# A change to a kernel

A Trainium2 kernel in Tile. Each change is traced through the code before it is run; then its result is given, and at the end why.

## The inputs

From the reference program:

~~~python
D_MODEL = 1024
BATCH = 1
SEQ = 1024
DEPTH = 1
N_META = 16
CHUNK = 128
META_PAD = (-N_META) % CHUNK
RET_HEADS = 8
RET_DK = 64
RET_DV = 128
RET_QK_W = RET_HEADS * RET_DK
RET_V_W = RET_HEADS * RET_DV
MLA_HEADS = 8
MLA_Q_RANK = 384
MLA_KV_RANK = 256
MLA_NOPE = 64
MLA_ROPE = 32
MLA_DV = 64
MLA_QK = MLA_NOPE + MLA_ROPE
D_FF = ((-(-8 * D_MODEL // 3) + 255) // 256) * 256
ROPE_BASE = 10000.0
RMS_EPS = 1e-6
GN_EPS = 1e-5
SPLIT_SIZES = (RET_QK_W, RET_QK_W, RET_V_W, RET_V_W, MLA_Q_RANK, MLA_KV_RANK, MLA_ROPE, D_MODEL, D_MODEL)
SPLIT_IDX = tuple(int(s) for s in np.cumsum(SPLIT_SIZES)[:-1])
D_IN = int(sum(SPLIT_SIZES))
kernel_name = "hybrid_retention_mla_gated_encoder"
_drawn_inputs = setup_inputs
def setup_inputs(seed: int = 0) -> dict:
    key = jax.random.key(seed)
    ks = jax.random.split(key, 24)
    f32 = jnp.float32
    def nrm(k, shape, fan_in):
        return jax.random.normal(k, shape, f32) * (fan_in ** -0.5)
    def gain(k, shape):
        return 1.0 + 0.02 * jax.random.normal(k, shape, f32)
    h_idx = jnp.arange(RET_HEADS, dtype=f32)
    gamma = 1.0 - 2.0 ** (-5.0 - h_idx)
    decay_base = jnp.log(-jnp.log(gamma))
    return {
        'x': jax.random.normal(ks[0], (BATCH, SEQ, D_MODEL), f32),
        'meta_tokens': jax.random.normal(ks[1], (N_META, D_MODEL), f32),
        'norm_mix_w': gain(ks[2], (DEPTH, D_MODEL)),
        'w_in': nrm(ks[3], (DEPTH, D_MODEL, D_IN), D_MODEL),
        'ret_decay_fwd': decay_base[None] + 0.05 * jax.random.normal(ks[4], (DEPTH, RET_HEADS), f32),
        'ret_decay_bwd': decay_base[None] + 0.05 * jax.random.normal(ks[5], (DEPTH, RET_HEADS), f32),
        'ret_gn_w': gain(ks[6], (DEPTH, RET_V_W)),
        'w_ret_out': nrm(ks[7], (DEPTH, RET_V_W, D_MODEL), RET_V_W),
        'mla_q_norm_w': gain(ks[8], (DEPTH, MLA_Q_RANK)),
        'w_uq': nrm(ks[9], (DEPTH, MLA_Q_RANK, MLA_HEADS * MLA_QK), MLA_Q_RANK),
        'mla_kv_norm_w': gain(ks[10], (DEPTH, MLA_KV_RANK)),
        'w_uk': nrm(ks[11], (DEPTH, MLA_KV_RANK, MLA_HEADS * MLA_NOPE), MLA_KV_RANK),
        'w_uv': nrm(ks[12], (DEPTH, MLA_KV_RANK, MLA_HEADS * MLA_DV), MLA_KV_RANK),
        'w_mla_out': nrm(ks[13], (DEPTH, MLA_HEADS * MLA_DV, D_MODEL), MLA_HEADS * MLA_DV),
        'w_o': nrm(ks[14], (DEPTH, D_MODEL, D_MODEL), D_MODEL),
        'norm_ffn_w': gain(ks[15], (DEPTH, D_MODEL)),
        'w_ffn_gate': nrm(ks[16], (DEPTH, D_MODEL, D_FF), D_MODEL),
        'w_ffn_up': nrm(ks[17], (DEPTH, D_MODEL, D_FF), D_MODEL),
        'w_ffn_down': nrm(ks[18], (DEPTH, D_FF, D_MODEL), D_FF),
        'norm_final_w': gain(ks[19], (D_MODEL,)),
    }
def setup_inputs(seed=0):
    import zlib
    import numpy as np
    out = dict(_drawn_inputs(seed))
    spreads = {}
    factors = {'norm_mix_w': 3.718,
     'ret_gn_w': 7.971,
     'mla_q_norm_w': 8.0,
     'mla_kv_norm_w': 8.0,
     'norm_ffn_w': 12.805,
     'norm_final_w': 8.057}
    for name, (base, spread) in spreads.items():
        noise = np.random.default_rng([zlib.crc32(name.encode()), seed]).standard_normal(out[name].shape)
        drawn = base * np.exp(spread * noise) if base else spread * noise
        out[name] = __import__('jax').numpy.asarray(drawn.astype(out[name].dtype))
    for name, factor in factors.items():
        out[name] = (out[name] * factor).astype(out[name].dtype)
    return out
~~~

## The kernel

This version passes the check below.

~~~python
from contextlib import ExitStack
import numpy as np
import concourse.bass as bass
import concourse.tile as tile
from concourse import mybir
from concourse.masks import make_identity
F32 = mybir.dt.float32
F32R = mybir.dt.float32r
AF = mybir.ActivationFunctionType
ALU = mybir.AluOpType
AX = mybir.AxisListType
PSUM = bass.MemoryType.PSUM
DRAM = bass.MemoryType.DRAM
P = 128
D = 1024
S = 1024
NM = 16
L = S + NM
H = 8
DFF = 2816
NF = DFF // P
KT = D // P
NB = S // P
EPS = 1e-6
GN_EPS = 1e-5
RCH = ((0, 512), (512, 512))
ACH = ((0, 348), (348, 346), (694, 346))
FG = ((0, 6), (6, 6), (12, 5), (17, 5))
C_MIX, C_FFN, C_FIN, C_GN, C_QN, C_KVN = 0, 8, 16, 24, 32, 35
NCOL = 37
def build(nc, tc, A, out, stop=None, dbg=None):
    top = ExitStack()
    pe, act, dve, pool = nc.tensor, nc.scalar, nc.vector, nc.gpsimd
    count = [0]
    def mk(pl, shape, tag, dt=F32):
        count[0] += 1
        return pl.tile(list(shape), dt, tag=tag, name=f"{tag}_{count[0]}")
    def sb(ctx, name, bufs=1, side=None, space=None):
        kw = {"reuse_waits": "tile"}
        if side:
            kw["side"] = side
        if space is not None:
            kw["space"] = space
            if space == DRAM:
                kw = {"space": space}
        return ctx.enter_context(tc.tile_pool(name=name, bufs=bufs, **kw))
    load = nc.sync.dma_start
    store = nc.sync.dma_start
    def f(t):
        return t.bitcast(F32)
    cp = sb(top, "const")
    dram = sb(top, "scratch", space=DRAM)
    ident = mk(cp, (P, P), "ident")
    make_identity(nc, ident)
    ones = mk(cp, (P, 1), "ones")
    pool.memset(ones, 1.0)
    eps_c = mk(cp, (P, 1), "eps")
    pool.memset(eps_c, EPS)
    gneps_c = mk(cp, (P, 1), "gneps")
    pool.memset(gneps_c, GN_EPS)
    cols = mk(cp, (P, NCOL), "cols")
    load(cols, A["cols"])
    rstd = mk(cp, (P, NB + 1), "rstd")
    rst2 = mk(cp, (P, NB + 1), "rst2")
    z_d = mk(dram, (H, P, S), "z_d")
    r_d = mk(dram, (KT, P, S), "r_d")
    s_d = mk(dram, (KT, P, S), "s_d")
    o_d = mk(dram, (4, P, S), "o_d")
    l_d = mk(dram, (H, NB, P), "l_d")
    def column(c):
        return cols[:, c : c + 1]
    def weights(pl, src, n, tag="w"):
        raw = mk(pl, (P, n), tag + "r")
        load(raw, src)
        hi = mk(pl, (P, n), tag + "h", F32R)
        lo = mk(pl, (P, n), tag + "l", F32R)
        act.copy(hi, raw)
        dve.tensor_sub(lo, raw, f(hi))
        return hi, lo
    def mm3(ps, sh, sl, mh, ml, start, stop):
        pe.matmul(ps, sh, mh, start=start, stop=False)
        pe.matmul(ps, sh, ml, start=False, stop=False)
        pe.matmul(ps, sl, mh, start=False, stop=stop)
    def gemm(ps, w, xs, kt, lo, n):
        wh, wl = w
        for k in range(kt):
            ks = slice(k * P, (k + 1) * P)
            xh, xl = xs[k]
            mm3(ps, wh[:, ks], wl[:, ks], xh[:, lo : lo + n], xl[:, lo : lo + n], k == 0, k == kt - 1)
    def token_sums(ps, sq, lo, blocks):
        for b in blocks:
            n = P if b < NB else NM
            pe.matmul(ps[:n, b : b + 1], sq[:, b * P - lo : b * P - lo + n], ones, start=True, stop=True)
    def both(fn, blocks):
        fn(P, slice(blocks[0], min(blocks[-1] + 1, NB)))
        if blocks[-1] == NB:
            fn(NM, slice(NB, NB + 1))
    def spread(pspool, tag, dst, col, blocks, lo=0, engine=None):
        for g in range(0, len(blocks), 4):
            bl = blocks[g : g + 4]
            ps = mk(pspool, (P, 512), tag)
            w = 0
            for b in bl:
                n = P if b < NB else NM
                pe.matmul(ps[:, w : w + n], col[:n, b : b + 1].broadcast_to([n, P]), ident[:n, :n], start=True, stop=True)
                w += n
            s0 = bl[0] * P - lo
            act.copy(dst[:, s0 : s0 + w], ps[:, :w])
    right = ExitStack()
    with ExitStack() as c1:
        wp = sb(c1, "w1", 3)
        up = sb(c1, "u")
        rbp = sb(c1, "rb")
        pm = sb(c1, "ps_mm", 4, space=PSUM)
        pc = sb(c1, "ps_core", 1, space=PSUM)
        uh = [mk(up, (P, L), f"uh{k}", F32R) for k in range(KT)]
        ul = [mk(up, (P, L), f"ul{k}", F32R) for k in range(KT)]
        u = list(zip(uh, ul))
        rstd_b = mk(rbp, (P, L), "rstd_b")
        with ExitStack() as c2:
            tb = sb(c2, "tables")
            dec = mk(tb, (P, 2 * H), "dec")
            dmat = [mk(tb, (P, P), f"dmat{h}") for h in range(H)]
            tf = [mk(tb, (P, P), f"tf{p}") for p in range(4)]
            tbk = [mk(tb, (P, P), f"tbk{p}") for p in range(4)]
            kwf = mk(tb, (P, H), "kwf")
            kwb = mk(tb, (P, H), "kwb")
            kwm = mk(tb, (P, H), "kwm")
            gch = mk(tb, (P, H), "gch")
            cosf = mk(tb, (P, L), "cosf")
            sinf = mk(tb, (P, L), "sinf")
            c3 = ExitStack()
            cw = sb(c3, "start", 1)
            cw2 = sb(c3, "start2", 2)
            idx = mk(cw, (P, 4 * P + 3), "idx")
            def rv_weights(p):
                return [weights(wp, A["w_rv"][p, :, i * 1024 : (i + 1) * 1024], 1024) for i in range(2)]
            def rv_block(ps, w, b, ks, n):
                for k in ks:
                    wh, wl = w[k // 4]
                    c = slice((k % 4) * 256, (k % 4) * 256 + 256)
                    t = slice(b * P, b * P + n)
                    mm3(ps[:n, :256], uh[k][:, t], ul[k][:, t], wh[:, c], wl[:, c], k == 0, k == KT - 1)
            def rv_out(v, ps, b, n):
                act.mul(v[:n, b, :], ps[:n, :256], rstd[:n, b : b + 1])
            ssa = mk(cw, (P, L), "ssa")
            ssb = mk(cw, (P, L), "ssb")
            w_rv0 = None
            early = [mk(pm, (P, 512), "mm") for _ in range(4)]
            for k in range(KT):
                xk = mk(cw2, (P, L), "xk")
                load(xk, A["xT"][k])
                if k == 0:
                    w_rv0 = rv_weights(0)
                act.mul(uh[k], xk, column(C_MIX + k))
                dve.scalar_tensor_tensor(ul[k], xk, column(C_MIX + k), f(uh[k]), ALU.mult, ALU.subtract)
                acc = ssa if k % 2 == 0 else ssb
                if k < 2:
                    act.square(acc, xk)
                else:
                    sq = mk(cw2, (P, L), "sq")
                    act.square(sq, xk)
                    pool.tensor_add(acc, acc, sq)
                for b in range(4):
                    rv_block(early[b], w_rv0, b, [k], P)
            pool.tensor_add(ssa, ssa, ssb)
            ps = mk(pc, (P, 512), "tr")
            token_sums(ps, ssa, 0, range(NB + 1))
            def fin(n, bs):
                act.activation(rst2[:n, bs], ps[:n, bs], AF.Sqrt, bias=eps_c[:n], scale=1.0 / D)
                dve.reciprocal(rstd[:n, bs], rst2[:n, bs])
                dve.tensor_mul(rst2[:n, bs], rstd[:n, bs], rstd[:n, bs])
            both(fin, range(NB + 1))
            spread(pc, "u", rstd_b, rstd, list(range(NB + 1)))
            load(idx, A["idx"])
            load(dec, A["dec"].broadcast_to([P, 2 * H]))
            load(cosf, A["cR"])
            load(sinf, A["sR"])
            dve.tensor_mul(cosf, cosf, rstd_b)
            dve.tensor_mul(sinf, sinf, rstd_b)
            act.activation(dec, dec, AF.Exp)
            dve.tensor_scalar(dec, dec, -1.0, None, ALU.mult)
            ip, im = idx[:, 0:P], idx[:, P : 2 * P]
            rowf, rowb = idx[:, 2 * P : 3 * P], idx[:, 3 * P : 4 * P]
            for h in range(H):
                lf, lb = dec[:, h : h + 1], dec[:, H + h : H + h + 1]
                t = mk(cw2, (P, P), "dt")
                dve.tensor_scalar(t, ip, lf, None, ALU.mult)
                dve.scalar_tensor_tensor(t, im, lb, t, ALU.mult, ALU.add)
                act.activation(t, t, AF.Exp)
                dve.tensor_scalar(dmat[h], t, 0.125, None, ALU.mult)
                act.activation(kwf[:, h : h + 1], idx[:, 4 * P : 4 * P + 1], AF.Exp, scale=lf)
                act.activation(kwb[:, h : h + 1], idx[:, 4 * P + 1 : 4 * P + 2], AF.Exp, scale=lb)
                act.activation(kwm[:NM, h : h + 1], idx[:NM, 4 * P + 2 : 4 * P + 3], AF.Exp, scale=lf[:NM])
                hs = slice((h % 2) * 64, (h % 2) * 64 + 64)
                act.activation(tf[h // 2][hs], rowf[hs], AF.Exp, scale=lf[hs])
                act.activation(tbk[h // 2][hs], rowb[hs], AF.Exp, scale=lb[hs])
            act.activation(gch[0:64], dec[0:64, 0:H], AF.Exp, scale=float(P))
            act.activation(gch[64:128], dec[64:128, H : 2 * H], AF.Exp, scale=float(P))
            dve.tensor_scalar(kwf, kwf, 0.125, None, ALU.mult)
            dve.tensor_scalar(kwb, kwb, 0.125, None, ALU.mult)
            dve.tensor_scalar(kwm[:NM], kwm[:NM], 0.125, None, ALU.mult)
            c3.close()
            cw = sb(c2, "core", 1)
            cw2 = sb(c2, "core2", 2)
            def project_v(p):
                v = mk(cw2, (P, NB + 1, 256), "v")
                w = w_rv0 if p == 0 else rv_weights(p)
                for b in range(NB + 1):
                    n = P if b < NB else NM
                    if p == 0 and b < 4:
                        t = early[b]
                    else:
                        t = mk(pm, (P, 512), "mm")
                        rv_block(t, w, b, range(KT), n)
                    rv_out(v, t, b, n)
                return v
            def project_rope(m, dst, chunks):
                w = weights(wp, A["w_in"][m], D)
                for lo, n in chunks:
                    ps = mk(pm, (P, 512), "mm")
                    gemm(ps[:, :n], w, u, KT, lo, n)
                    sw = mk(cw2, (P, 512), "sw")
                    for a, b in ((0, 32), (32, 0), (64, 96), (96, 64)):
                        act.copy(sw[a : a + 32, :n], ps[b : b + 32, :n])
                    c = slice(lo, lo + n)
                    dve.tensor_mul(dst[:, c], ps[:, :n], cosf[:, c])
                    dve.tensor_mul(sw[:, :n], sw[:, :n], sinf[:, c])
                    pool.tensor_add(dst[:, c], dst[:, c], sw[:, :n])
            def project_gate(m, dst):
                w = weights(wp, A["w_in"][m], D)
                for lo, n in RCH:
                    ps = mk(pm, (P, 512), "mm")
                    gemm(ps, w, u, KT, lo, n)
                    t = mk(cw2, (P, 512), "sw")
                    dve.tensor_mul(t, ps, rstd_b[:, lo : lo + n])
                    act.activation(dst[:, lo : lo + n], t, AF.Silu)
            def core(p, v, rq, rk, sil):
                kw = mk(cw, (P, NB, 2, P), "kw")
                km = mk(cw, (P, 2, 64), "km")
                for g in range(2):
                    ps = mk(pc, (P, 4, P), "tr")
                    for c in range(4):
                        pe.transpose(ps[:, c, :], rk[:, (4 * g + c) * P : (4 * g + c + 1) * P], ident)
                    for h in range(2):
                        hh = 2 * p + h
                        src = ps[:, :, h * 64 : h * 64 + 64]
                        act.mul(kw[:, 4 * g : 4 * g + 4, h, 0:64], src, kwf[:, hh : hh + 1])
                        dve.tensor_scalar(kw[:, 4 * g : 4 * g + 4, h, 64:128], src, kwb[:, hh : hh + 1], None, ALU.mult)
                ps = mk(pc, (P, 4, P), "tr")
                pe.transpose(ps[:NM, 0, :], rk[:, S:L], ident)
                for h in range(2):
                    hh = 2 * p + h
                    act.mul(km[:NM, h, :], ps[:NM, 0, h * 64 : h * 64 + 64], kwm[:NM, hh : hh + 1])
                for h in range(2):
                    hh = 2 * p + h
                    hs = slice(h * 64, h * 64 + 64)
                    vs = slice(h * P, (h + 1) * P)
                    qw = mk(cw2, (P, NB, P), "qw")
                    rq3 = rq[hs].rearrange("p (c i) -> p c i", i=P)
                    pool.tensor_mul(qw[0:64], rq3, tf[p][hs].unsqueeze(1).broadcast_to([64, NB, P]))
                    pool.tensor_mul(qw[64:128], rq3, tbk[p][hs].unsqueeze(1).broadcast_to([64, NB, P]))
                    st = mk(cw2, (P, NB, P), "st")
                    um = mk(pc, (P, 4, P), "tr")
                    pe.matmul(um[:64, 0, :], km[:NM, h, :], v[:NM, NB, vs], start=True, stop=True)
                    act.copy(st[0:64, 0, :], um[:64, 0, :])
                    pool.memset(st[64:128, NB - 1, :], 0.0)
                    ups = [mk(pc, (P, 4, P), f"u{'' if g == 0 else 1}") for g in range(2)]
                    for c in range(NB):
                        pe.matmul(ups[c // 4][:, c % 4, :], kw[:, c, h, :], v[:, c, vs], start=True, stop=True)
                    g64f, g64b = gch[0:64, hh : hh + 1], gch[64:128, hh : hh + 1]
                    for c in range(NB - 1):
                        dve.scalar_tensor_tensor(
                            st[0:64, c + 1, :], st[0:64, c, :], g64f, ups[c // 4][0:64, c % 4, :], ALU.mult, ALU.add)
                        b = NB - 1 - c
                        dve.scalar_tensor_tensor(
                            st[64:128, b - 1, :], st[64:128, b, :], g64b, ups[b // 4][64:128, b % 4, :], ALU.mult, ALU.add)
                    for g in range(2):
                        sc = mk(pc, (P, 4, P), "tr")
                        for c in range(4):
                            t = slice((4 * g + c) * P, (4 * g + c + 1) * P)
                            pe.matmul(sc[:, c, :], rk[hs, t], rq[hs, t], start=True, stop=True)
                        a = mk(cw2, (P, 4, P), "a")
                        dve.tensor_mul(a, sc, dmat[hh].unsqueeze(1).broadcast_to([P, 4, P]))
                        y = mk(pc, (P, 4, P), "y")
                        for c in range(4):
                            b = 4 * g + c
                            pe.matmul(y[:, c, :], a[:, c, :], v[:, b, vs], start=True, stop=False)
                            pe.matmul(y[:, c, :], qw[:, b, :], st[:, b, :], start=False, stop=True)
                        bn = mk(cw2, (P, 4, 6), "bn")
                        mv = mk(cw2, (P, 4, 2), "mv")
                        sd = mk(cw2, (P, 4), "sd")
                        for c in range(4):
                            dve.bn_stats(bn[:, c, :], y[:, c, :])
                            dve.bn_aggr(mv[:, c, :], bn[:, c, :])
                        act.activation(sd, mv[:, :, 1], AF.Sqrt, bias=gneps_c)
                        dve.reciprocal(sd, sd)
                        yn = mk(cw2, (P, 4, P), "yn")
                        for c in range(4):
                            dve.tensor_scalar(yn[:, c, :], y[:, c, :], mv[:, c, 0:1], sd[:, c : c + 1], ALU.subtract, ALU.mult)
                        yt = mk(pc, (P, 4, P), "tr")
                        for c in range(4):
                            pe.transpose(yt[:, c, :], yn[:, c, :], ident)
                        zt = mk(cw2, (P, 4 * P), "zt")
                        dve.scalar_tensor_tensor(
                            zt, yt.rearrange("p c i -> p (c i)"), column(C_GN + hh), sil[h][:, g * 512 : g * 512 + 512],
                            ALU.mult, ALU.mult)
                        store(z_d[hh, :, g * 512 : g * 512 + 512], zt)
            for p in range(4):
                v = project_v(p)
                rq = mk(cw2, (P, S), "rq")
                rk = mk(cw2, (P, L), "rk")
                project_rope(p, rq, RCH)
                project_rope(4 + p, rk, ACH)
                sil = []
                for h in range(2):
                    t = mk(cw, (P, S), f"sil{h}")
                    project_gate(8 + 2 * p + h, t)
                    sil.append(t)
                core(p, v, rq, rk, sil)
        with ExitStack() as c2:
            gp = sb(c2, "gates", 2)
            zp = sb(c2, "z")
            z = []
            for k in range(KT):
                raw = mk(gp, (P, S), "zraw")
                load(raw, z_d[k])
                zh = mk(zp, (P, S), f"zh{k}", F32R)
                zl = mk(zp, (P, S), f"zl{k}", F32R)
                act.copy(zh, raw)
                pool.tensor_sub(zl, raw, f(zh))
                z.append((zh, zl))
            def gate(m, lo, n):
                ps = mk(pm, (P, 512), "mm")
                gemm(ps, m, u, KT, lo, n)
                t = mk(gp, (P, 512), "gt")
                dve.tensor_mul(t, ps, rstd_b[:, lo : lo + n])
                g = mk(gp, (P, 512), "g", F32)
                act.activation(g, t, AF.Sigmoid)
                return g
            for m in range(KT):
                w = weights(wp, A["w_in"][24 + m], D)
                for lo, n in RCH:
                    store(s_d[m, :, lo : lo + n], gate(w, lo, n))
            for m in range(KT):
                w = weights(wp, A["w_in"][16 + m], D)
                wo = weights(wp, A["w_ro"][m], D)
                for lo, n in RCH:
                    g = gate(w, lo, n)
                    ps = mk(pm, (P, 512), "mm")
                    gemm(ps, wo, z, KT, lo, n)
                    dve.tensor_mul(g, ps, g)
                    store(r_d[m, :, lo : lo + n], g)
        ap = sb(right, "latent", 1, side="right")
        cq = [(mk(ap, (P, S), f"cqh{k}", F32R), mk(ap, (P, S), f"cql{k}", F32R)) for k in range(3)]
        ckv = [(mk(ap, (P, L), f"ckh{k}", F32R), mk(ap, (P, L), f"ckl{k}", F32R)) for k in range(2)]
        krh, krl = mk(ap, (48, L), "krh", F32R), mk(ap, (48, L), "krl", F32R)
        vt = mk(ap, (P, NB + 1, H, P), "vt", F32R)
        sq_c = mk(ap, (P, NB + 1), "sq_c")
        skv_c = mk(ap, (P, NB + 1), "skv_c")
        with ExitStack() as c2:
            lp = sb(c2, "lat", 1)
            def latent(m0, nk, dst, chunks, cw0, width, col, post, blocks):
                ss = mk(lp, (P, width), "ss")
                for k in range(nk):
                    w = weights(wp, A["w_in"][m0 + k], D)
                    for lo, n in chunks:
                        c = slice(lo, lo + n)
                        ps = mk(pm, (P, 512), "mm")
                        gemm(ps[:, :n], w, u, KT, lo, n)
                        hi, low = dst[k]
                        act.mul(hi[:, c], ps[:, :n], column(cw0 + k))
                        dve.scalar_tensor_tensor(low[:, c], ps[:, :n], column(cw0 + k), f(hi)[:, c], ALU.mult, ALU.subtract)
                        if k == 0:
                            act.square(ss[:, c], ps[:, :n])
                        else:
                            t = mk(lp, (P, 512), "lsq")
                            act.square(t[:, :n], ps[:, :n])
                            pool.tensor_add(ss[:, c], ss[:, c], t[:, :n])
                ps = mk(pc, (P, 512), "tr")
                token_sums(ps, ss, 0, blocks)
                def fin(n, bs):
                    dve.scalar_tensor_tensor(col[:n, bs], ps[:n, bs], 1.0 / (nk * P), rst2[:n, bs], ALU.mult, ALU.mult)
                    act.activation(col[:n, bs], col[:n, bs], AF.Sqrt, bias=eps_c[:n])
                    dve.reciprocal(col[:n, bs], col[:n, bs])
                    dve.scalar_tensor_tensor(col[:n, bs], col[:n, bs], post, rstd[:n, bs], ALU.mult, ALU.mult)
                both(fin, blocks)
            latent(35, 2, ckv, ACH, C_KVN, L, skv_c, 1.0, range(NB + 1))
            wkr = weights(wp, A["w_kr"], KT * 48)
            for lo, n in ACH:
                c = slice(lo, lo + n)
                ps = mk(pm, (P, 512), "mm")
                for k in range(KT):
                    ks = slice(k * 48, (k + 1) * 48)
                    mm3(ps[:48, :n], wkr[0][:, ks], wkr[1][:, ks], uh[k][:, c], ul[k][:, c], k == 0, k == KT - 1)
                cm, sm = mk(lp, (NM, 348), "cm"), mk(lp, (NM, 348), "sm")
                load(cm[:, :n], A["cM"][:NM, c])
                load(sm[:, :n], A["sM"][:NM, c])
                kr = mk(lp, (48, 348), "kr")
                pool.memset(kr, 0.0)
                k1, k2 = mk(lp, (NM, 348), "k1"), mk(lp, (NM, 348), "k2")
                dve.tensor_mul(k1[:, :n], ps[0:16, :n], rstd_b[0:16, c])
                dve.tensor_mul(k2[:, :n], ps[32:48, :n], rstd_b[32:48, c])
                ta, tb_ = mk(lp, (NM, 348), "ta"), mk(lp, (NM, 348), "tb")
                dve.tensor_mul(ta[:, :n], k1[:, :n], cm[:, :n])
                dve.tensor_mul(tb_[:, :n], k2[:, :n], sm[:, :n])
                dve.tensor_sub(kr[0:16, :n], ta[:, :n], tb_[:, :n])
                ta, tb_ = mk(lp, (NM, 348), "ta"), mk(lp, (NM, 348), "tb")
                dve.tensor_mul(ta[:, :n], k1[:, :n], sm[:, :n])
                dve.tensor_mul(tb_[:, :n], k2[:, :n], cm[:, :n])
                dve.tensor_add(kr[32:48, :n], ta[:, :n], tb_[:, :n])
                act.copy(krh[:, c], kr[:, :n])
                dve.tensor_sub(krl[:, c], kr[:, :n], f(krh)[:, c])
            latent(32, 3, cq, RCH, C_QN, S, sq_c, 96.0**-0.5, range(NB))
            wuv = weights(wp, A["w_uv"], D)
            for b in range(NB + 1):
                n = P if b < NB else NM
                t = slice(b * P, b * P + n)
                ps = mk(pm, (P, 512), "mm")
                for k in range(2):
                    ks = slice(k * 512, (k + 1) * 512)
                    mm3(ps[:n], ckv[k][0][:, t], ckv[k][1][:, t], wuv[0][:, ks], wuv[1][:, ks], k == 0, k == 1)
                ps3 = ps[:n].rearrange("p (h d) -> p h d", d=64)
                act.mul(vt[:n, b, :, 0:64], ps3, skv_c[:n, b : b + 1])
                dve.scalar_tensor_tensor(
                    vt[:n, b, :, 64:128], ps3, skv_c[:n, b : b + 1], f(vt)[:n, b, :, 0:64], ALU.mult, ALU.subtract)
    with ExitStack() as c1:
        qk = sb(c1, "qk", 2)
        wa = sb(c1, "wa", 2)
        ps_s = sb(c1, "ps_s", 4, space=PSUM)
        ps_t = sb(c1, "ps_t", 2, space=PSUM)
        ps_o = sb(c1, "ps_o", 1, space=PSUM)
        ps_m = sb(c1, "ps_m", 1, space=PSUM)
        qr_d = [[mk(dram, (P, S), f"qr{i}{j}") for j in range(2)] for i in range(2)]
        with ExitStack() as c2:
            rp = sb(c2, "rope", 1)
            rp2 = sb(c2, "rope2", 2)
            wx = [weights(wa, A["w_uq"][4 + i], 384, "q") for i in range(2)]
            for lo, n in RCH:
                c = slice(lo, lo + n)
                cm, sm = mk(rp, (P, 512), "qcm"), mk(rp, (P, 512), "qsm")
                load(cm, A["cM"][:, c])
                load(sm, A["sM"][:, c])
                xx = []
                for i in range(2):
                    ps = mk(ps_m, (P, 512), "m")
                    gemm(ps, wx[i], cq, 3, lo, n)
                    t = mk(rp, (P, 512), f"x{i}")
                    act.copy(t, ps)
                    xx.append(t)
                for i in range(2):
                    ta, tb_ = mk(rp, (P, 512), "ra"), mk(rp, (P, 512), "rb_")
                    dve.tensor_mul(ta, xx[i], cm)
                    pool.tensor_mul(tb_, xx[1 - i], sm)
                    (dve.tensor_add if i else dve.tensor_sub)(ta, ta, tb_)
                    hi, lw = mk(rp2, (P, 512), "rh", F32R), mk(rp2, (P, 512), "rl", F32R)
                    act.copy(hi, ta)
                    dve.tensor_sub(lw, ta, f(hi))
                    store(qr_d[i][0][:, c], f(hi))
                    store(qr_d[i][1][:, c], f(lw))
        w1 = sb(c1, "att1", 1)
        w2 = sb(c1, "att2", 2)
        ptp = sb(c1, "pt", 2)
        skv_b = mk(w1, (P, L), "skv_b")
        spread(ps_t, "t", skv_b, skv_c, list(range(NB + 1)))
        def heads(p):
            wq = weights(wa, A["w_uq"][p], 384, "q")
            wk = weights(wa, A["w_uk"][p], 256, "k")
            qs, ks = [], []
            for h in range(2):
                hh = 2 * p + h
                q = [mk(qk, (96, S), f"q{j}", F32R) for j in range(2)]
                k = [mk(qk, (96, L), f"k{j}", F32R) for j in range(2)]
                for j, kj in enumerate((krh, krl)):
                    load(f(k[j])[64:80], f(kj)[0:16])
                    load(f(k[j])[80:96], f(kj)[32:48])
                    for i in range(2):
                        load(f(q[j])[64 + 16 * i : 80 + 16 * i], qr_d[i][j][hh * 16 : hh * 16 + 16])
                qs.append(q)
                ks.append(k)
            for lo, n in ACH:
                c = slice(lo, lo + n)
                ps = mk(ps_m, (P, 512), "m")
                gemm(ps[:, :n], wk, ckv, 2, lo, n)
                for h in range(2):
                    hs = slice(64 * h, 64 * h + 64)
                    kf = mk(w2, (64, 348), "kf")
                    dve.tensor_mul(kf[:, :n], ps[hs, :n], skv_b[hs, c])
                    act.copy(ks[h][0][0:64, c], kf[:, :n])
                    pool.tensor_sub(ks[h][1][0:64, c], kf[:, :n], f(ks[h][0])[0:64, c])
            for lo, n in RCH:
                c = slice(lo, lo + n)
                ps = mk(ps_m, (P, 512), "m")
                gemm(ps, wq, cq, 3, lo, n)
                for h in range(2):
                    hs = slice(64 * h, 64 * h + 64)
                    act.copy(qs[h][0][0:64, c], ps[hs])
                    dve.tensor_sub(qs[h][1][0:64, c], ps[hs], f(qs[h][0])[0:64, c])
            return qs, ks
        def attend(hh, q, k):
            ou = mk(w2, (64, S), "ou")
            sums = mk(w2, (P, NB, 3), "sums")
            for qc in range(4):
                pth = mk(ptp, (P, NB + 1, 256), "pth", F32R)
                ptl = mk(ptp, (P, NB + 1, 256), "ptl", F32R)
                tm = None
                prs = []
                for s in range(2):
                    qb = 2 * qc + s
                    t = slice(qb * P, (qb + 1) * P)
                    mx = mk(w2, (P, 3), "mx")
                    nm = mk(w2, (P, 2), "nm")
                    pr = mk(w2, (P, L), "pr")
                    sps = []
                    for j, (lo, n) in enumerate(ACH):
                        ps = mk(ps_s, (P, 512), "s")
                        c = slice(lo, lo + n)
                        mm3(ps[:, :n], q[0][:, t], q[1][:, t], k[0][:, c], k[1][:, c], True, True)
                        dve.reduce_max(mx[:, j : j + 1], ps[:, :n], axis=AX.X)
                        sps.append(ps)
                    dve.tensor_reduce(nm[:, 0:1], mx, axis=AX.X, op=ALU.max, negate=True)
                    dve.tensor_mul(nm[:, 1:2], nm[:, 0:1], sq_c[:, qb : qb + 1])
                    for j, (lo, n) in enumerate(ACH):
                        act.activation(pr[:, lo : lo + n], sps[j][:, :n], AF.Exp, bias=nm[:, 1:2],
                                       scale=sq_c[:, qb : qb + 1], accum_out=sums[:, qb, j : j + 1])
                    prs.append(pr)
                    for g in range(2):
                        tp = mk(ps_t, (P, 4, P), "t")
                        for i in range(4):
                            b = 4 * g + i
                            pe.transpose(tp[:, i, :], pr[:, b * P : (b + 1) * P], ident)
                        d = (slice(None), slice(4 * g, 4 * g + 4), slice(s * P, (s + 1) * P))
                        act.copy(pth[d], tp)
                        dve.tensor_sub(ptl[d], tp, f(pth)[d])
                tm = mk(ps_t, (P, 4, P), "t")
                for s in range(2):
                    pe.transpose(tm[:NM, s, :], prs[s][:, S:L], ident)
                tmf = tm[:NM, 0:2, :].rearrange("p s i -> p (s i)")
                act.copy(pth[:NM, NB, :], tmf)
                dve.tensor_sub(ptl[:NM, NB, :], tmf, f(pth)[:NM, NB, :])
                po = mk(ps_o, (P, 512), "o")
                for b in range(NB + 1):
                    n = P if b < NB else NM
                    for x, j in ((pth, 0), (ptl, 1)):
                        pe.matmul(po[:, :256], vt[:n, b, hh, :], x[:n, b, :], start=(b == 0 and j == 0), stop=(b == NB and j == 1))
                tmp = mk(w2, (64, 256), "ot")
                act.copy(tmp, po[64:128, :256])
                dve.tensor_add(ou[:, qc * 256 : qc * 256 + 256], po[0:64, :256], tmp)
            sm = mk(w2, (P, NB), "sm")
            dve.tensor_reduce(sm, sums, axis=AX.X, op=ALU.add)
            dve.reciprocal(sm, sm)
            tp = mk(ps_t, (P, 4, P), "t")
            pe.transpose(tp[:NB, 0, :], sm, ident)
            rr = mk(w2, (NB, P), "rr")
            act.copy(rr, tp[:NB, 0, :])
            store(l_d[hh], rr)
            lb = mk(w1, (64, S), "lb")
            load(lb, l_d[hh].rearrange("b i -> (b i)").unsqueeze(0).broadcast_to([64, S]))
            pool.tensor_mul(ou, ou, lb)
            store(o_d[hh // 2, (hh % 2) * 64 : (hh % 2) * 64 + 64, :], ou)
        for p in range(4):
            qs, ks = heads(p)
            for h in range(2):
                attend(2 * p + h, qs[h], ks[h])
    right.close()
    with ExitStack() as c1:
        wp = sb(c1, "w3", 3)
        hp = sb(c1, "h2")
        h2 = [[mk(hp, (P, 512), f"h2{m}{c}") for c in range(2)] for m in range(KT)]
        pm = sb(c1, "ps_mm3", 6, space=PSUM)
        pr_ = sb(c1, "ps_r3", 2, space=PSUM)
        r2c = mk(hp, (P, NB + 1), "r2c")
        rs2_b = mk(hp, (P, S), "rs2_b")
        slot = sb(c1, "slot", 56)
        t3 = sb(c1, "t3", 2)
        ssum = [mk(hp, (P, 512), f"ssum{c}") for c in range(2)]
        def slots():
            return mk(slot, (P, 512), "slot", F32R), mk(slot, (P, 512), "slot", F32R)
        def gemm_s(ps, w, xs, kt, c):
            wh, wl = w
            for k in range(kt):
                ks = slice(k * P, (k + 1) * P)
                xh, xl = xs[k][c]
                mm3(ps, wh[:, ks], wl[:, ks], xh, xl, k == 0, k == kt - 1)
        o = []
        for k in range(4):
            oc = []
            for c in range(2):
                raw = mk(t3, (P, 512), "ta3")
                load(raw, o_d[k, :, c * 512 : c * 512 + 512])
                oh, ol = slots()
                act.copy(oh, raw)
                dve.tensor_sub(ol, raw, f(oh))
                oc.append((oh, ol))
            o.append(oc)
        mg = []
        for m in range(KT):
            w = weights(wp, A["w_mo"][m], 512)
            mc = []
            for c in range(2):
                cs = slice(c * 512, c * 512 + 512)
                sg, r = mk(t3, (P, 512), "tb3"), mk(t3, (P, 512), "tc3")
                load(sg, s_d[m, :, cs])
                load(r, r_d[m, :, cs])
                ps = mk(pm, (P, 512), "mm")
                gemm_s(ps, w, o, 4, c)
                dve.tensor_mul(sg, ps, sg)
                pool.tensor_add(r, r, sg)
                gh, gl = slots()
                act.copy(gh, r)
                dve.tensor_sub(gl, r, f(gh))
                mc.append((gh, gl))
            mg.append(mc)
        def norm_cols(ss_c, c, dst):
            ps = mk(pr_, (P, 512), "r3")
            bl = range(4 * c, 4 * c + 4)
            token_sums(ps, ss_c, c * 512, bl)
            bs = slice(4 * c, 4 * c + 4)
            act.activation(r2c[:, bs], ps[:, bs], AF.Sqrt, bias=eps_c, scale=1.0 / D)
            dve.reciprocal(r2c[:, bs], r2c[:, bs])
            spread(pr_, "r3", dst, r2c, list(bl))
        u2 = [[None, None] for _ in range(KT)]
        for c in range(2):
            for m in range(KT):
                w = weights(wp, A["w_o"][m], D)
                xk = mk(t3, (P, 512), "ta3")
                load(xk, A["xT"][m, :, c * 512 : c * 512 + 512])
                ps = mk(pm, (P, 512), "mm")
                gemm_s(ps, w, mg, KT, c)
                dve.tensor_add(h2[m][c], ps, xk)
                hi, lw = slots()
                act.mul(hi, h2[m][c], column(C_FFN + m))
                dve.scalar_tensor_tensor(lw, h2[m][c], column(C_FFN + m), f(hi), ALU.mult, ALU.subtract)
                u2[m][c] = (hi, lw)
                if m == 0:
                    act.square(ssum[c], h2[m][c])
                else:
                    t = mk(t3, (P, 512), "tc3")
                    act.square(t, h2[m][c])
                    pool.tensor_add(ssum[c], ssum[c], t)
            norm_cols(ssum[c], c, rs2_b)
        for gi, (g0, gn) in enumerate(FG):
            hid = []
            for j in range(g0, g0 + gn):
                wg = weights(wp, A["w_g"][j], D)
                wu = weights(wp, A["w_u"][j], D)
                hc = []
                for c in range(2):
                    cs = slice(c * 512, c * 512 + 512)
                    pg = mk(pm, (P, 512), "mm")
                    gemm_s(pg, wg, u2, KT, c)
                    pu = mk(pm, (P, 512), "mm")
                    gemm_s(pu, wu, u2, KT, c)
                    tg, tu = mk(t3, (P, 512), "ta3"), mk(t3, (P, 512), "tb3")
                    dve.tensor_mul(tg, pg, rs2_b[:, cs])
                    act.activation(tg, tg, AF.Silu)
                    dve.tensor_mul(tu, pu, rs2_b[:, cs])
                    pool.tensor_mul(tu, tu, tg)
                    hh, hl = slots()
                    act.copy(hh, tu)
                    dve.tensor_sub(hl, tu, f(hh))
                    hc.append((hh, hl))
                hid.append(hc)
            last = gi == len(FG) - 1
            order = [(m, c) for c in range(2) for m in range(KT)] if last else [(m, c) for m in range(KT) for c in range(2)]
            w, wm = None, None
            for m, c in order:
                if w is None or wm != m:
                    w, wm = weights(wp, A["w_d"][m, :, g0 * P : (g0 + gn) * P], gn * P), m
                ps = mk(pm, (P, 512), "mm")
                gemm_s(ps, w, hid, gn, c)
                dve.tensor_add(h2[m][c], ps, h2[m][c])
                if last:
                    if m == 0:
                        act.square(ssum[c], h2[m][c])
                    else:
                        t = mk(t3, (P, 512), "tc3")
                        act.square(t, h2[m][c])
                        pool.tensor_add(ssum[c], ssum[c], t)
                    if m == KT - 1:
                        norm_cols(ssum[c], c, rs2_b)
                        for i in range(KT):
                            cs = slice(c * 512, c * 512 + 512)
                            dve.scalar_tensor_tensor(h2[i][c], h2[i][c], column(C_FIN + i), rs2_b[:, cs], ALU.mult, ALU.mult)
                            store(out[i, :, cs], h2[i][c])
    top.close()
def _tiles(w):
    k, m = w.shape
    return w.reshape(k // P, P, m // P, P).transpose(2, 1, 0, 3).reshape(m // P, P, k)
def host_arrays(inp):
    g = {n: np.asarray(a) for n, a in inp.items()}
    x = g["x"][0]
    w_in = g["w_in"][0]
    cut = np.cumsum([512, 512, 1024, 1024, 384, 256, 32, 1024, 1024])[:-1]
    rq, rk, rv, rg, wcq, wckv, wkr, wg1, wg2 = np.split(w_in, cut, axis=1)
    a = {}
    a["xT"] = np.concatenate([x, g["meta_tokens"]], axis=0).T.reshape(KT, P, L)
    a["w_in"] = np.concatenate([_tiles(t) for t in (rq, rk, rg, wg1, wg2, wcq, wckv)], axis=0)
    a["w_rv"] = rv.reshape(KT, P, 4, 256).transpose(2, 1, 0, 3).reshape(4, P, KT * 256)
    pad = np.zeros((D, 16), np.float32)
    a["w_kr"] = np.concatenate([wkr[:, :16], pad, wkr[:, 16:]], axis=1).reshape(KT, P, 48).transpose(1, 0, 2).reshape(P, KT * 48)
    a["w_ro"] = _tiles(g["w_ret_out"][0])
    a["w_mo"] = _tiles(g["w_mla_out"][0])
    a["w_o"] = _tiles(g["w_o"][0])
    uq = g["w_uq"][0].reshape(384, H, 96)
    a["w_uq"] = _tiles(np.concatenate(
        [uq[:, :, :64].reshape(384, 512), uq[:, :, 64:80].reshape(384, P), uq[:, :, 80:].reshape(384, P)], axis=1))
    a["w_uk"] = _tiles(g["w_uk"][0])
    a["w_uv"] = g["w_uv"][0].reshape(2, P, 512).transpose(1, 0, 2).reshape(P, 1024)
    a["w_g"] = _tiles(g["w_ffn_gate"][0])
    a["w_u"] = _tiles(g["w_ffn_up"][0])
    a["w_d"] = _tiles(g["w_ffn_down"][0])
    vec = [g[n].reshape(-1) for n in ("norm_mix_w", "norm_ffn_w", "norm_final_w", "ret_gn_w", "mla_q_norm_w", "mla_kv_norm_w")]
    a["cols"] = np.concatenate(vec).reshape(NCOL, P).T
    a["dec"] = np.concatenate([g["ret_decay_fwd"].reshape(-1), g["ret_decay_bwd"].reshape(-1)]).reshape(1, 2 * H)
    pos = np.concatenate([np.arange(NM, L), np.arange(NM)]).astype(np.float32)
    def rot(half):
        inv = np.float32(10000.0) ** (-np.arange(half, dtype=np.float32) / np.float32(half))
        ang = inv.astype(np.float32)[:, None] * pos[None, :]
        return np.cos(ang).astype(np.float32), np.sin(ang).astype(np.float32)
    c, s = rot(32)
    a["cR"] = np.concatenate([c, c, c, c], axis=0)
    a["sR"] = np.concatenate([-s, s, -s, s], axis=0)
    c, s = rot(16)
    a["cM"] = np.tile(c, (H, 1))
    a["sM"] = np.tile(s, (H, 1))
    i = np.arange(P, dtype=np.float32)
    rel = i[None, :] - i[:, None]
    one = np.ones((P, 1), np.float32)
    a["idx"] = np.concatenate(
        [np.maximum(rel, 0), np.maximum(-rel, 0), one * (i + 1)[None], one * (P - i)[None],
         (P - 1 - i)[:, None], i[:, None], (NM - 1 - i)[:, None]], axis=1).astype(np.float32)
    return {n: np.ascontiguousarray(t, dtype=np.float32) for n, t in a.items()}
def kernel(**inputs):
    import concourse.bacc as bacc
    from concourse.bass_utils import run_bass_kernel_spmd
    arrays = host_arrays(inputs)
    nc = bacc.Bacc("TRN2", target_bir_lowering=False, num_devices=1)
    aps = {n: nc.dram_tensor("in_" + n, a.shape, mybir.dt.from_np(a.dtype), kind="ExternalInput").ap() for n, a in arrays.items()}
    out = nc.dram_tensor("out_y", (KT, P, S), F32, kind="ExternalOutput").ap()
    with tile.TileContext(nc) as tc:
        build(nc, tc, aps, out)
    r = run_bass_kernel_spmd(nc, [{"in_" + n: a for n, a in arrays.items()}], core_ids=[0])
    y = np.asarray(r.results[0]["out_y"])
    return np.ascontiguousarray(y.reshape(D, S).T).reshape(1, S, D)
~~~

## The check

Each version is built for the chip and then run in the instruction-level simulator with its race detector on. The run must end, and the outputs must be finite and agree with the reference within bounds. A version can fail by a data race, a semaphore race, a deadlock, NaN or inf, wrong values, a read of memory that it has not written, or a refusal by the build. The simulator fills memory that was never written with NaN and refuses most reads of bytes that still belong to an earlier tile. Tile gives a tile its slot at its first write; tiles of one tag take their slots in the order in which the code first writes them, while other ready work may be reordered; a deadlock over slots is found when the kernel is built.

## Change 1, to the kernel above

~~~diff
--- before.py
+++ after.py
@@ -133,8 +133,8 @@
             cw = sb(c3, "start", 1)
             cw2 = sb(c3, "start2", 2)
             idx = mk(cw, (P, 4 * P + 3), "idx")
-            def rv_weights(p):
-                return [weights(wp, A["w_rv"][p, :, i * 1024 : (i + 1) * 1024], 1024) for i in range(2)]
+            def rv_weights(p, i):
+                return weights(wp, A["w_rv"][p, :, i * 1024 : (i + 1) * 1024], 1024)
             def rv_block(ps, w, b, ks, n):
                 for k in ks:
                     wh, wl = w[k // 4]
@@ -143,35 +143,37 @@
                     mm3(ps[:n, :256], uh[k][:, t], ul[k][:, t], wh[:, c], wl[:, c], k == 0, k == KT - 1)
             def rv_out(v, ps, b, n):
                 act.mul(v[:n, b, :], ps[:n, :256], rstd[:n, b : b + 1])
-            ssa = mk(cw, (P, L), "ssa")
-            ssb = mk(cw, (P, L), "ssb")
-            w_rv0 = None
-            early = [mk(pm, (P, 512), "mm") for _ in range(4)]
+            w_rv0 = []
+            early = [mk(pc, (P, 2, 256), t) for t in ("tr", "u", "u1", "y")]
+            ps = mk(pm, (P, 512), "mm")
             for k in range(KT):
                 xk = mk(cw2, (P, L), "xk")
                 load(xk, A["xT"][k])
-                if k == 0:
-                    w_rv0 = rv_weights(0)
+                if k % 4 == 0:
+                    w_rv0.append(rv_weights(0, k // 4))
                 act.mul(uh[k], xk, column(C_MIX + k))
                 dve.scalar_tensor_tensor(ul[k], xk, column(C_MIX + k), f(uh[k]), ALU.mult, ALU.subtract)
-                acc = ssa if k % 2 == 0 else ssb
-                if k < 2:
-                    act.square(acc, xk)
-                else:
-                    sq = mk(cw2, (P, L), "sq")
-                    act.square(sq, xk)
-                    pool.tensor_add(acc, acc, sq)
-                for b in range(4):
-                    rv_block(early[b], w_rv0, b, [k], P)
-            pool.tensor_add(ssa, ssa, ssb)
-            ps = mk(pc, (P, 512), "tr")
-            token_sums(ps, ssa, 0, range(NB + 1))
+                sq = mk(cw2, (P, L), "sq")
+                act.square(sq, xk)
+                wh, wl = w_rv0[k // 4]
+                c = slice((k % 4) * 256, (k % 4) * 256 + 256)
+                for b in range(NB):
+                    t = slice(b * P, b * P + P)
+                    e = early[b // 2][:, b % 2, :]
+                    s = k == 0 and b % 2 == 0
+                    pe.matmul(e, uh[k][:, t], wh[:, c], start=s, stop=False, skip_group_check=True)
+                    pe.matmul(e, uh[k][:, t], wl[:, c], start=False, stop=False, skip_group_check=True)
+                    pe.matmul(e, ul[k][:, t], wh[:, c], start=False, stop=k == KT - 1, skip_group_check=True)
+                for b in range(NB + 1):
+                    n = P if b < NB else NM
+                    pe.matmul(ps[:n, b : b + 1], sq[:, b * P : b * P + n], ones, start=k == 0 and b == 0,
+                              stop=k == KT - 1, skip_group_check=True)
             def fin(n, bs):
                 act.activation(rst2[:n, bs], ps[:n, bs], AF.Sqrt, bias=eps_c[:n], scale=1.0 / D)
                 dve.reciprocal(rstd[:n, bs], rst2[:n, bs])
                 dve.tensor_mul(rst2[:n, bs], rstd[:n, bs], rstd[:n, bs])
             both(fin, range(NB + 1))
-            spread(pc, "u", rstd_b, rstd, list(range(NB + 1)))
+            spread(pm, "mm", rstd_b, rstd, list(range(NB + 1)))
             load(idx, A["idx"])
             load(dec, A["dec"].broadcast_to([P, 2 * H]))
             load(cosf, A["cR"])
@@ -205,11 +207,11 @@
             cw2 = sb(c2, "core2", 2)
             def project_v(p):
                 v = mk(cw2, (P, NB + 1, 256), "v")
-                w = w_rv0 if p == 0 else rv_weights(p)
+                w = w_rv0 if p == 0 else [rv_weights(p, i) for i in range(2)]
                 for b in range(NB + 1):
                     n = P if b < NB else NM
-                    if p == 0 and b < 4:
-                        t = early[b]
+                    if p == 0 and b < NB:
+                        t = early[b // 2][:, b % 2, :]
                     else:
                         t = mk(pm, (P, 512), "mm")
                         rv_block(t, w, b, range(KT), n)
@@ -352,9 +354,10 @@
                     dve.tensor_mul(g, ps, g)
                     store(r_d[m, :, lo : lo + n], g)
         ap = sb(right, "latent", 1, side="right")
+        wa = sb(right, "wa", 1, side="right")
         cq = [(mk(ap, (P, S), f"cqh{k}", F32R), mk(ap, (P, S), f"cql{k}", F32R)) for k in range(3)]
         ckv = [(mk(ap, (P, L), f"ckh{k}", F32R), mk(ap, (P, L), f"ckl{k}", F32R)) for k in range(2)]
-        krh, krl = mk(ap, (48, L), "krh", F32R), mk(ap, (48, L), "krl", F32R)
+        kr_d = [mk(dram, (48, L), f"kr{j}") for j in range(2)]
         vt = mk(ap, (P, NB + 1, H, P), "vt", F32R)
         sq_c = mk(ap, (P, NB + 1), "sq_c")
         skv_c = mk(ap, (P, NB + 1), "skv_c")
@@ -409,8 +412,11 @@
                 dve.tensor_mul(ta[:, :n], k1[:, :n], sm[:, :n])
                 dve.tensor_mul(tb_[:, :n], k2[:, :n], cm[:, :n])
                 dve.tensor_add(kr[32:48, :n], ta[:, :n], tb_[:, :n])
-                act.copy(krh[:, c], kr[:, :n])
-                dve.tensor_sub(krl[:, c], kr[:, :n], f(krh)[:, c])
+                krh = mk(lp, (48, 348), "krh", F32R)
+                act.copy(krh, kr)
+                dve.tensor_sub(kr, kr, f(krh))
+                store(kr_d[0][:, c], f(krh)[:, :n])
+                store(kr_d[1][:, c], kr[:, :n])
             latent(32, 3, cq, RCH, C_QN, S, sq_c, 96.0**-0.5, range(NB))
             wuv = weights(wp, A["w_uv"], D)
             for b in range(NB + 1):
@@ -425,9 +431,8 @@
                 dve.scalar_tensor_tensor(
                     vt[:n, b, :, 64:128], ps3, skv_c[:n, b : b + 1], f(vt)[:n, b, :, 0:64], ALU.mult, ALU.subtract)
     with ExitStack() as c1:
-        qk = sb(c1, "qk", 2)
-        wa = sb(c1, "wa", 2)
-        ps_s = sb(c1, "ps_s", 4, space=PSUM)
+        qk = sb(c1, "qk", 3)
+        ps_s = sb(c1, "ps_s", 2, space=PSUM)
         ps_t = sb(c1, "ps_t", 2, space=PSUM)
         ps_o = sb(c1, "ps_o", 1, space=PSUM)
         ps_m = sb(c1, "ps_m", 1, space=PSUM)
@@ -460,6 +465,7 @@
                     store(qr_d[i][1][:, c], f(lw))
         w1 = sb(c1, "att1", 1)
         w2 = sb(c1, "att2", 2)
+        w3 = sb(c1, "att3", 3)
         ptp = sb(c1, "pt", 2)
         skv_b = mk(w1, (P, L), "skv_b")
         spread(ps_t, "t", skv_b, skv_c, list(range(NB + 1)))
@@ -471,9 +477,9 @@
                 hh = 2 * p + h
                 q = [mk(qk, (96, S), f"q{j}", F32R) for j in range(2)]
                 k = [mk(qk, (96, L), f"k{j}", F32R) for j in range(2)]
-                for j, kj in enumerate((krh, krl)):
-                    load(f(k[j])[64:80], f(kj)[0:16])
-                    load(f(k[j])[80:96], f(kj)[32:48])
+                for j in range(2):
+                    load(f(k[j])[64:80], kr_d[j][0:16])
+                    load(f(k[j])[80:96], kr_d[j][32:48])
                     for i in range(2):
                         load(f(q[j])[64 + 16 * i : 80 + 16 * i], qr_d[i][j][hh * 16 : hh * 16 + 16])
                 qs.append(q)
@@ -499,7 +505,7 @@
             return qs, ks
         def attend(hh, q, k):
             ou = mk(w2, (64, S), "ou")
-            sums = mk(w2, (P, NB, 3), "sums")
+            sums = mk(w2, (P, NB), "sums")
             for qc in range(4):
                 pth = mk(ptp, (P, NB + 1, 256), "pth", F32R)
                 ptl = mk(ptp, (P, NB + 1, 256), "ptl", F32R)
@@ -508,21 +514,18 @@
                 for s in range(2):
                     qb = 2 * qc + s
                     t = slice(qb * P, (qb + 1) * P)
-                    mx = mk(w2, (P, 3), "mx")
-                    nm = mk(w2, (P, 2), "nm")
-                    pr = mk(w2, (P, L), "pr")
-                    sps = []
-                    for j, (lo, n) in enumerate(ACH):
-                        ps = mk(ps_s, (P, 512), "s")
-                        c = slice(lo, lo + n)
-                        mm3(ps[:, :n], q[0][:, t], q[1][:, t], k[0][:, c], k[1][:, c], True, True)
-                        dve.reduce_max(mx[:, j : j + 1], ps[:, :n], axis=AX.X)
-                        sps.append(ps)
-                    dve.tensor_reduce(nm[:, 0:1], mx, axis=AX.X, op=ALU.max, negate=True)
-                    dve.tensor_mul(nm[:, 1:2], nm[:, 0:1], sq_c[:, qb : qb + 1])
-                    for j, (lo, n) in enumerate(ACH):
-                        act.activation(pr[:, lo : lo + n], sps[j][:, :n], AF.Exp, bias=nm[:, 1:2],
-                                       scale=sq_c[:, qb : qb + 1], accum_out=sums[:, qb, j : j + 1])
+                    mx = mk(w3, (P, 2), "mx")
+                    nm = mk(w3, (P, 1), "nm")
+                    pr = mk(w3, (P, L), "pr")
+                    for j in range(2):
+                        ps = mk(ps_s, (P, 2, 512), "s")
+                        for i in range(2):
+                            c = slice(j * 520 + i * 260, j * 520 + i * 260 + 260)
+                            mm3(ps[:, i, :260], q[0][:, t], q[1][:, t], k[0][:, c], k[1][:, c], True, True)
+                        dve.tensor_scalar(pr[:, j * 520 : j * 520 + 520].rearrange("p (i n) -> p i n", n=260), ps[:, :, :260],
+                                          sq_c[:, qb : qb + 1], None, ALU.mult, ALU.max, accum_out=mx[:, j : j + 1])
+                    dve.tensor_reduce(nm, mx, axis=AX.X, op=ALU.max, negate=True)
+                    act.activation(pr, pr, AF.Exp, bias=nm, accum_out=sums[:, qb : qb + 1])
                     prs.append(pr)
                     for g in range(2):
                         tp = mk(ps_t, (P, 4, P), "t")
@@ -547,8 +550,7 @@
                 act.copy(tmp, po[64:128, :256])
                 dve.tensor_add(ou[:, qc * 256 : qc * 256 + 256], po[0:64, :256], tmp)
             sm = mk(w2, (P, NB), "sm")
-            dve.tensor_reduce(sm, sums, axis=AX.X, op=ALU.add)
-            dve.reciprocal(sm, sm)
+            dve.reciprocal(sm, sums)
             tp = mk(ps_t, (P, 4, P), "t")
             pe.transpose(tp[:NB, 0, :], sm, ident)
             rr = mk(w2, (NB, P), "rr")
@@ -558,10 +560,13 @@
             load(lb, l_d[hh].rearrange("b i -> (b i)").unsqueeze(0).broadcast_to([64, S]))
             pool.tensor_mul(ou, ou, lb)
             store(o_d[hh // 2, (hh % 2) * 64 : (hh % 2) * 64 + 64, :], ou)
+        qs, ks = heads(0)
         for p in range(4):
-            qs, ks = heads(p)
-            for h in range(2):
-                attend(2 * p + h, qs[h], ks[h])
+            attend(2 * p, qs[0], ks[0])
+            nxt = heads(p + 1) if p < 3 else None
+            attend(2 * p + 1, qs[1], ks[1])
+            if nxt:
+                qs, ks = nxt
     right.close()
     with ExitStack() as c1:
         wp = sb(c1, "w3", 3)
~~~

### Trace

1. The diff, in its order:
   - `rv_weights(p, i)` returns one (hi, lo) pair per call (pool `w1`, tags `wr`, `wh`, `wl`, 3 buffers).
   - `early` moves to `pc`, tags `tr`, `u`, `u1`, `y`, each (P, 2, 256). The sums tile `ps` is one `mm` tile, accumulated over k. `ssa` and `ssb` go.
   - `spread` for `rstd_b` uses `pm`, tag `mm`.
   - `project_v(0)` takes blocks 0..7 from `early`.
   - `wa` moves from `sb(c1, "wa", 2)` to `sb(right, "wa", 1, side="right")`. `krh`, `krl` are replaced by DRAM `kr_d`, with a small `krh` in `lp`.
   - `qk` goes 2→3 buffers; `ps_s` goes 4→2, with tiles of (P, 2, 512).
   - A new pool `w3` holds `mx`, `nm`, `pr` with 3 buffers.
   - Scores are now scaled and copied to `pr` by DVE with a max accumulator, then Exp runs in place. `sums` becomes (P, NB).
   - `heads(p + 1)` is issued between the two `attend` calls.

2. Early accumulation: does the odd block of each bank add onto stale data? At k=0, b=0 the first matmul has start=True, covers 128 partitions, and by the Trainium skill's PSUM page clears the bits of the whole 2 KiB bank on the four quadrants. b=1 starts with start=False in columns 256..511, where the bits are clear, so it overwrites. At k=3 all flags are False and both halves add. At k=7 the third matmul stops. Banks b=2/3, 4/5 and 6/7 behave alike. No second start falls in a bank, so both halves hold full sums.

3. Sums tile: start occurs only at k=0, b=0, with M=128, clearing the bank in all quadrants. Columns 1..7 overwrite at k=0 and add later. Column 8 has M=16 and `fin(NM, ...)` reads only 16 partitions of it. Each of 8 `sq` tiles contributes, which equals the old `ssa + ssb`.

4. Weights: `w_rv0[0]` arrives at k=0 and `w_rv0[1]` at k=4; two of three slots are used, and k=4 reads index 1, just appended. `project_v(0)`, b=8 calls `rv_block` with the two-entry list. PSUM: `pm` 4 plus `pc` 4 gives 8 banks. `core(0)` takes `tr` only after `rv_out` has read `early[0]`, and `rv_out` needs nothing from `core`. `spread` needs three `mm` tiles beside `ps`, which fits in four.

5. Space in the latent phase, bytes per partition padded to 32: const 896; `w1` 9×4096 = 36864; `u` 16×4160 = 66560; `rb` 4160; `ap` 24576+16640+36864+128 = 78208; `wa` 3×1536+3×1024 = 7680; `lp` 4160+2048+8×1408 = 17472. The total is 211840, against about 208 KiB. It fits by about 1,000.

6. Space in attention: const 896; right side 85888; `qk` 3×16512 = 49536; `att1` 8256; `att2` 2×7104 = 14208; `att3` 3×4224 = 12672; `pt` 36864. The total is 208320, which leaves about 4,500. PSUM: `ps_s` 2×2, `ps_t` 2, `ps_o` 1, `ps_m` 1, so 8 banks.

7. `kr_d`: are there unwritten bytes? `kr` is zeroed over all 348 columns, then rows 0..15 and 32..47 get n columns. `krh` copies the full tile, and the stores write [:n] at c. The three chunks cover 0..1040, before `heads` loads rows 0..16 and 32..48. Rows 16..31 are zero. All bytes read are written.

8. `wa` now has one buffer per tag. Which users hold two tiles of one tag? In `heads`, `wq` uses `qr/qh/ql` and `wk` uses `kr/kh/kl`, so one each. The unchanged rope line is different: `wx = [weights(wa, A["w_uq"][4 + i], 384, "q") for i in range(2)]`. Both calls take `qr`, `qh`, `ql`. With two buffers both pairs could live together; now `wx[0]` and `wx[1]` compete for one slot per tag.

9. Can `wx[0]` be released before `wx[1]` is needed? The loop is `for lo, n in RCH:` with `for i in range(2): ps = mk(ps_m, (P, 512), "m"); gemm(ps, wx[i], cq, 3, lo, n)`. The gemms run in this code order:
   - G1: lo=0, i=0, reads `wx[0]`
   - G2: lo=0, i=1, reads `wx[1]`
   - G3: lo=512, i=0, reads `wx[0]`
   - G4: lo=512, i=1, reads `wx[1]`

   The raw tile is harmless: the second load can take slot `qr` once `wx[0]`'s copy and subtract are done. But `act.copy(hi, raw)` for `wx[1]` is the first write of the second `qh` tile and needs the first released. That release depends on every reader of the first `qh`, G3 included.

10. Could G3 be moved ahead of G2, since its operands `wx[0]` and `cq` are ready? G3 writes a new `m` tile. `ps_m` has one slot, and tiles of one tag are first written in code order, so G3's tile comes after G2's and also needs G2's tile released. G2 needs `wx[1]`, which needs the `qh` slot, which needs G3. The cycle is: write of `wx[1]` hi → release of `wx[0]` hi → G3 → `m` slot after G2 → G2 → `wx[1]` hi. The `ql` tag closes the same cycle. Nothing in the diff alters `wx`, the loop or `ps_m`, so no schedule escapes.

11. Remaining places, briefly. `heads(p + 1)` takes the third `qk` slot for its first head and, for the second, the slot of the head whose `attend(2p)` is already issued; that closes. `pr` has two live per `qc` and three slots. Each score group of 260 columns sits in its own bank of the (P, 2, 512) tile, so start=True clears nothing of the other. The DVE read has a single PSUM tensor input and an SBUF pointer scalar. The max is taken after scaling by the positive `sq_c`, so bias `-max` matches the Exp input.

12. Weighing: the early accumulation, spaces and attention rework hold on the printed lines. The one-buffer `wa` against the two live rope weight pairs forms a slot cycle that is certain on every order, and a cycle over slots is met when the kernel is built, before any value is computed. The forecast is a deadlock at `wx` in the rope section.

Verdict before the run: it deadlocks (chance of passing: 3 in 100).

### Result

The version deadlocked.

~~~text
DeadlockException: Deadlock detected!
Tile qr_833_6048 (needed by I-6049, InstDMACopy from kernel.py::74) is waiting for a slot of tag 'qr' of pool 'wa' (bufs=1); all of that tag's slots are held by qr_798_5912.
Tile kr_1132_7499 (needed by I-7500, InstDMACopy from kernel.py::74) is waiting for a slot of tag 'kr' of pool 'wa' (bufs=1); all of that tag's slots are held by kr_943_6572.
Tile qh_799_5914 (needed by I-5916, InstTensorCopy from kernel.py::77) is waiting for a slot of tag 'qh' of pool 'wa' (bufs=1); all of that tag's slots are held by qh_796_5908.
Tile kh_944_6574 (needed by I-6576, InstTensorCopy from kernel.py::77) is waiting for a slot of tag 'kh' of pool 'wa' (bufs=1); all of that tag's slots are held by kh_837_6056.
Tile qcm_815_5968 (needed by I-5970, InstDMACopy from kernel.py::447) is waiting for a slot of tag 'qcm' of pool 'rope' (bufs=1); all of that tag's slots are held by qcm_801_5918.
Tile qsm_816_5969 (needed by I-5971, InstDMACopy from kernel.py::448) is waiting for a slot of tag 'qsm' of pool 'rope' (bufs=1); all of that tag's slots are held by qsm_802_5919.
Tile t_832_6045 (needed by I-6046, InstMatmult from kernel.py::105) is waiting for a slot of tag 't' of pool 'ps_t' (bufs=2); all of that tag's slots are held by t_830_6033, t_831_6039.
Tile k0_952_6592 (needed by I-6594, InstDMACopy from kernel.py::481) is waiting for a slot of tag 'k0' of pool 'qk' (bufs=3); all of that tag's slots are held by k0_841_6062, k0_845_6074, k0_948_6580.
Tile k1_953_6593 (needed by I-6598, InstDMACopy from kernel.py::481) is waiting for a slot of tag 'k1' of pool 'qk' (bufs=3); all of that tag's slots are held by k1_842_6063, k1_846_6075, k1_949_6581.
If the tiles on a line above must be live at the same time, raise bufs= for their tag or give some of them another tag.
  line 746, in kernel: with tile.TileContext(nc) as tc:
~~~

## Trying a fix

Steps 8 to 10 found it: `qh_799_5914`, the second rope pair's high half, waits at I-5916 for the only `qh` slot of `wa`, held by `qh_796_5908`. A repair can supply a second home; widening `wa`'s `k` tags would exceed the latent phase's roughly 1,000 spare bytes.

~~~diff
--- before.py
+++ after.py
@@ -441,5 +441,5 @@
             rp = sb(c2, "rope", 1)
             rp2 = sb(c2, "rope2", 2)
-            wx = [weights(wa, A["w_uq"][4 + i], 384, "q") for i in range(2)]
+            wx = [weights((wa, rp)[i], A["w_uq"][4 + i], 384, "q") for i in range(2)]
             for lo, n in RCH:
                 c = slice(lo, lo + n)
~~~

`wx[0]` stays in `wa` and `wx[1]` gets its own three tiles in `rope`, so both pairs can be live together, and `heads(0)` takes the `qh` and `ql` slots of `wa` after G3, the last reader of `wx[0]`. The addition is 4608 bytes: const 896, right side 85888, `qk` 49536, `rope` 16896 and `rope2` 8192 total 161408 of about 208 KiB. The latent total is unchanged. The risk left is a hidden fault in the untested score reduction or the interleaved `heads`, whose slot orders close on paper. Chance of passing: 82 in 100.

The patched version passed the check.

The run confirms that separate slots for the two rope pairs remove the cycle and that no second fault lay behind it; the patched version was not run on a chip. It cures the fault for the check without taking back any line of the change. The try names `wa`'s `k` tags, but the tags that are short here are the `q` ones; a second buffer for those three is 3 × 1536 = 4608 bytes, also more than the roughly 1,000 to spare. Given up is an early load of `wx[1]`, whose `rope` tiles wait for the last use of the earlier tiles on their bytes. Untested: putting i outside the chunk loop and keeping both chunks' `x` tiles.

## Why change 1 failed

The rule is the stated slot behaviour: a tile takes its slot at its first write, the slot frees after the last use of the tile before it, and tiles of one tag are first written in code order. So a tag needs a slot for every tile that must be live at once. Before the change `sb(c1, "wa", 2)` gave each rope pair its own slots. The link through `m` is read from the code; the message does not list it.

On a chip. The build stops while the instructions are being ordered, so no program exists and nothing reaches a chip.

The trace in hindsight. The forecast was right, and by the real cause. Step 8 decided it by asking which users of the one-buffer `wa` hold two tiles of a tag, and reaching the unchanged `wx` line. Steps 9 and 10 closed the cycle, and they hold. Step 9 also rightly called the raw tile harmless at that point: the second `qr` tile, `qr_798_5912`, got the slot.

The totals of steps 5 and 6 recount to 211840 and 208320 bytes.

The patched version keeps the early accumulation, `kr_d`, the score rework and the `heads` reordering, so its pass supports what steps 2 to 7 and 11 conclude about them under this check.

To carry over. When a pool loses buffers or moves, list every user of each tag, including calls the diff leaves alone, and count the tiles live together: a list built once and indexed in alternation inside a loop needs one slot per entry where, as here with the `m` tiles, the first writes of another tag keep the uses in code order.
